# A change to a kernel

A Trainium2 kernel in Tile for eight cores. Each change is traced through the code before it is run; then its result is given, and at the end why.

## The inputs

From the reference program:

~~~python
D_MODEL = 1024
BATCH = 1
SEQ = 512
DEPTH = 1
ML_HEADS = 4
ML_HEAD_DIM = 128
ML_WIDTH = ML_HEADS * ML_HEAD_DIM
ML_CHUNK = 128
CONV_WIDTH = 4
ATT_Q_HEADS = 8
ATT_KV_HEADS = 2
ATT_HEAD_DIM = 64
ATT_WIDTH = ATT_Q_HEADS * ATT_HEAD_DIM
ATT_KV_WIDTH = ATT_KV_HEADS * ATT_HEAD_DIM
WINDOW = 128
ROPE_THETA = 10000.0
D_MIX = ML_WIDTH + ATT_WIDTH
COL_SIZES = (2 * ML_WIDTH, ML_WIDTH, ML_WIDTH, ML_HEADS, ML_HEADS, ATT_WIDTH, ATT_KV_WIDTH, ATT_KV_WIDTH)
SPLIT_POINTS = tuple(sum(COL_SIZES[:i + 1]) for i in range(len(COL_SIZES) - 1))
D_IN_PROJ = sum(COL_SIZES)
N_GROUPS = 4
EXPERTS_PER_GROUP = 8
N_EXPERTS = N_GROUPS * EXPERTS_PER_GROUP
TOP_K_INNER = 2
D_EXPERT = 256
LN_EPS = 1e-5
ALPHA = (2.0 * DEPTH) ** 0.25
BETA = (8.0 * DEPTH) ** -0.25
kernel_name = "hymba_mlstm_swa_hiermoe_deepnorm"
~~~

The reference program's inputs, by name, type and shape, before any split over the cores:

~~~text
x: bfloat16 [1, 512, 1024]
w_in: bfloat16 [1, 1024, 2824]
conv_w: bfloat16 [1, 4, 1024]
conv_b: bfloat16 [1, 1024]
mlstm_gate_bias: bfloat16 [1, 2, 4]
mlstm_norm_w: bfloat16 [1, 512]
attn_sinks: bfloat16 [1, 8]
w_out: bfloat16 [1, 1024, 1024]
ln1_w: bfloat16 [1, 1024]
ln1_b: bfloat16 [1, 1024]
w_group_router: bfloat16 [1, 1024, 4]
b_group_router: bfloat16 [1, 4]
w_expert_router: bfloat16 [1, 1024, 32]
b_expert_router: bfloat16 [1, 32]
w_exp_gate: bfloat16 [1, 32, 1024, 256]
w_exp_up: bfloat16 [1, 32, 1024, 256]
w_exp_down: bfloat16 [1, 32, 256, 1024]
ln2_w: bfloat16 [1, 1024]
ln2_b: bfloat16 [1, 1024]
~~~

## The kernel

This version passes the check below. Parts that the changes do not touch are left out, as marked.

~~~python
import math
import ml_dtypes
import numpy as np
import concourse.bass as bass
from concourse import mybir
from concourse.libnrt import PhysicalAddress
from concourse.replica_groups import get_dma_mask_from_physical, logical_to_physical_core_id
AL = mybir.AluOpType
AF = mybir.ActivationFunctionType
BF = mybir.dt.bfloat16
F32 = mybir.dt.float32
ALPHA = 2.0 ** 0.25
EPS = 1e-5
CAP = 64
EXT = 32
GROUPS = [list(range(8))]
def input_shard_spec():
    e = ("core_a", "core_b", "hbm")
    return {
        "w_exp_gate": (None, e, None, None),
        "w_exp_up": (None, e, None, None),
        "w_exp_down": (None, e, None, None),
    }
def _constants():
    ident = np.eye(128, dtype=np.float32)
    rot = np.zeros((128, 128), np.float32)
    for m in range(128):
        if m % 64 < 32:
            rot[m + 32, m] = -1.0
        else:
            rot[m - 32, m] = 1.0
    k, m = np.meshgrid(np.arange(128), np.arange(128), indexing="ij")
    strict = (k < m).astype(np.float32)
    fold = np.zeros((128, 4, 64), np.float32)
    for s in range(4):
        for p in range(16):
            fold[p::16, s, 16 * s + p] = 1.0
    cb = np.concatenate([ident, rot, strict, np.ones((128, 128), np.float32), fold.reshape(128, 256), np.repeat(np.eye(128, 4, dtype=np.float32), 64, 1)], 1)
    pair = 0.5 * (k % 64 == m % 64)
    iota = np.tile(np.arange(CAP, dtype=np.float32)[None] + 1, (128, 1))
    tie = np.tile(0.125 * (np.arange(32, dtype=np.float32) % 4)[None], (128, 1))
    quad = 0.25 * (k % 32 == m % 32)
    cf = np.concatenate([ident, (k <= m).astype(np.float32), pair, iota, iota + CAP, tie, quad], 1).astype(np.float32)
    hd = np.arange(128) % 32
    inv = (10000.0 ** (-np.arange(32, dtype=np.float32) / np.float32(32))).astype(np.float32)[hd]
    pos = np.arange(640, dtype=np.float32) - 128
    ang = inv[:, None] * pos[None, :]
    cs = np.stack([np.cos(ang), np.sin(ang)], 1).astype(np.float32)
    i = np.arange(64)[:, None]
    j = np.arange(192)[None, :]
    band = (j <= i + 128) & (j > i)
    am = np.zeros((8, 128, 192), np.float32)
    for c in range(8):
        ok = band & (64 * c - 128 + j >= 0)
        am[c] = np.tile(np.where(ok, 0.0, -1e9), (2, 1))
    s = np.arange(128)[:, None]
    t = np.arange(64)[None, :]
    cm = np.stack([np.where(s <= t + 64 * q, 0.0, -1e30) for q in range(2)])
    per = np.zeros((8, 128, 640), np.float32)
    for c in range(8):
        per[c, :, 0:384] = cs[:, :, 64 * c : 64 * c + 192].reshape(128, 384)
        per[c, :, 384:576] = am[c]
        per[c, :, 576:640] = cm[c % 2]
    b = ml_dtypes.bfloat16
    return cb.astype(b), cf, per.astype(b)
def kernel(tc, ins, outs):
    nc = tc.nc
    cb_, cf_, per_ = _constants()
    cb_d = nc.inline_tensor(cb_, name="kcb")
    cf_d = nc.inline_tensor(cf_, name="kcf")
    per_d = nc.inline_tensor(per_, name="kper")
    with tc.sbuf_pool(name="sb", bufs=1) as sb, tc.psum_pool(name="ps", bufs=8) as pp, tc.manual_schedule(
        engines={mybir.EngineType.PE, mybir.EngineType.SP, mybir.EngineType.Pool}
    ):
        n_names = [0]
        def T(shape, dt=BF, name=None, tag=None):
            n_names[0] += 1
            tag = tag or name or f"t{n_names[0]}"
            return sb.tile(shape, dt, name=f"{tag}_{n_names[0]}", tag=tag)
        def PS(shape=(128, 512), dt=F32, name=None):
            n_names[0] += 1
            return pp.tile(list(shape), dt, name=name or f"p{n_names[0]}", tag="bank")
        V, S, G, P = nc.vector, nc.scalar, nc.gpsimd, nc.tensor
# ... lines 84 to 88 left out
        D = nc.sync
        D.dma_start(out=x_sb[:, 0], in_=ins["x"][0, 0:128, :])
        S.dma_start(out=cb[:, 0:128], in_=cb_d[:, 0:128])
# ... lines 92 to 97 left out
        fold = cb[:, 512:768].rearrange("p (s m) -> p s m", s=4)
        identf, utri, pairm = (cf[:, 128 * q : 128 * q + 128] for q in range(3))
        tie, quadm = cf[:, 512:544], cf[:, 544:672]
        W = ins["w_in"][0].rearrange("(k p) n -> p k n", p=128)
        wgt = T([128, 8, 8], BF, "wgt")
# ... lines 103 to 109 left out
        G.dma_start(out=gball[:], in_=ins["mlstm_gate_bias"][:, :, :])
# ... lines 111 to 131 left out
        WO = ins["w_out"][0]
# ... lines 133 to 141 left out
        G.dma_start(out=sink[0:64, :], in_=ins["attn_sinks"][0, 0:4].partition_broadcast(64))
        G.dma_start(out=sink[64:128, :], in_=ins["attn_sinks"][0, 4:8].partition_broadcast(64))
        lnrow = T([128, 1024], BF, "lnrow")
        V.memset(lnrow[:], 0.0)
        for q, nm in enumerate(("ln1_w", "ln1_b", "ln2_w", "ln2_b")):
            G.dma_start(out=lnrow[q : q + 1, :], in_=ins[nm][:, :])
        wg = T([128, 4, 8, 256], BF, "wg")
        wu = T([128, 4, 8, 256], BF, "wu")
        wd = T([128, 4, 2, 1024], BF, "wd")
        eld = []
        for e in range(4):
            eld.append(D.dma_start(out=wg[:, e], in_=ins["w_exp_gate"][0, e].rearrange("(k p) n -> p k n", p=128)))
            eld.append(D.dma_start(out=wu[:, e], in_=ins["w_exp_up"][0, e].rearrange("(k p) n -> p k n", p=128)))
        for e in range(2):
            eld.append(D.dma_start(out=wd[:, e], in_=ins["w_exp_down"][0, e].rearrange("(k p) n -> p k n", p=128)))
        xT = T([128, 8, 704], BF, "xT")
        V.memset(xT[:, :, 0:128], 0.0)
        V.memset(xT[:, :, 640:704], 0.0)
        ones_r = T([1, 512], BF, "ones_r")
        V.memset(ones_r[:], 1.0)
        vaug = T([128, 4, 129], BF, "vaug")
        V.memset(vaug[:, :, 128:129], 1.0)
        onesf = T([128, 128], F32, "onesf")
        V.memset(onesf[:], 1.0)
        zrow = T([1, 512], F32, "zrow")
        V.memset(zrow[:], 0.0)
        mhalf = T([128, 2], F32, "mhalf")
        V.memset(mhalf[:], -0.5)
        ukp = T([128, 516], BF, "ukp")
        V.memset(ukp[:, 0:4], 0.0)
        snd = T([128, 8, 64], BF, "snd")
        V.memset(snd[:], 0.0)
        zero4 = T([128, 4], F32, "zero4")
        V.memset(zero4[:], 0.0)
        fa = T([128, 2, 8, 256], BF, "fa")
        G.memset(fa[:], 0.0)
        epsr = T([1, 3], F32, "epsr")
        V.memset(epsr[:], 0.0)
        V.memset(epsr[:, 1:2], EPS / ALPHA**2)
        S.preload_act_table_set("natural_log_exp_and_others")
        def warm(n, cols=512):
            if n == 0:
                return
            pf = PS()
            for _ in range(n):
                P.matmul(pf[:, 0:cols], lhsT=fill[:, 0:128], rhs=fill[:, 0:cols], start=True, stop=True, skip_group_check=True)
        def fills(bank, n):
            for _ in range(n):
                P.matmul(bank[:, 384:512], lhsT=fill[:, 0:128], rhs=fill[:, 0:128], start=True, stop=True, skip_group_check=True)
        warm(5)
        for c in range(4):
            pt = PS((128, 8, 128), BF)
            for k in range(8):
                P.transpose(pt[:, k, :], x_sb[:, c, 128 * k : 128 * k + 128], ident)
            dst = xT[:, :, 128 + 128 * c : 256 + 128 * c]
            V.tensor_copy(dst[:, 0:5], pt[:, 0:5])
            S.copy(dst[:, 5:8], pt[:, 5:8])
        iob = T([128, 2, CAP], BF, "iob")
        V.tensor_copy(iob[:], cf[:, 384:512].rearrange("p (a c) -> p a c", a=2))
        xw = T([128, 8, 192], BF, "xw")
        xq = T([128, 8, 4, 68], BF, "xq")
        V.tensor_copy(
            xq[:], xT[:, :, bass.ds(jj * 64 + 124, 512)].rearrange("p k (i t) -> p k i t", t=128)[:, :, :, 0:68]
        )
        V.tensor_copy(xw[:], xT[:, :, bass.ds(pid * 64, 192)])
        warm(2)
        V.tensor_copy(wv[:, :, 128], wgt[:, :, bass.ds(hh, 1)].squeeze(2))
        V.tensor_copy(wv[:, :, 129], wgt[:, :, bass.ds(hh + 4, 1)].squeeze(2))
        gb = T([1, 2], BF, "gb")
        V.tensor_copy(gb[:], gball[:, :, bass.ds(hh, 1)].squeeze(2))
        gates = T([128, 4, 2], F32, "gates")
        for c2 in range(2):
            pv = PS((128, 2, 130))
            for q in range(2):
                c = 2 * c2 + q
                for k in range(8):
                    P.matmul(
# ... lines 219 to 221 left out
                        start=(k == 0),
                        stop=False,
                        skip_group_check=True,
                    )
                P.matmul(pv[:, q, 128:130], lhsT=ones_r[:, 0:128], rhs=gb[:], start=False, stop=True, skip_group_check=True)
            V.tensor_copy(gates[:, 2 * c2 : 2 * c2 + 2, :], pv[:, :, 128:130])
            S.copy(vaug[:, 2 * c2 : 2 * c2 + 2, 0:128], pv[:, :, 0:128])
        gi, gf = gates[:, :, 0], gates[:, :, 1]
        ga = T([128, 4], F32, "ga")
        S.activation(ga[:], gf, AF.Abs)
        S.activation(ga[:], ga[:], AF.Exp, scale=-1.0)
        S.activation(ga[:], ga[:], AF.Ln, bias=1.0)
        gt = T([1, 4], F32, "gt")
        S.activation(gt[:], ga[0:1, :], AF.Tanh)
        lf = T([128, 4], F32, "lf")
        V.scalar_tensor_tensor(lf[:], gf, 0.0, ga[:], AL.min, AL.subtract)
        lfs = T([128, 4], F32, "lfs")
        V.tensor_tensor_scan(lfs[:], lf[:], zero4[:], 0.0, AL.add, AL.add)
        pr = PS((128, 16), BF)
        P.transpose(pr[:, 0:9], rows[:, :], ident[0:9, 0:9])
# ... lines 242 to 250 left out
        G.dma_start(out=wr[:, :, 0:4], in_=ins["w_group_router"][0].rearrange("(k p) n -> p k n", p=128))
        G.dma_start(out=wr[:, :, 4:36], in_=ins["w_expert_router"][0].rearrange("(k p) n -> p k n", p=128))
        G.dma_start(out=brow[:, 0:4], in_=ins["b_group_router"][:, :])
        G.dma_start(out=brow[:, 4:36], in_=ins["b_expert_router"][:, :])
# ... lines 255 to 264 left out
        for t in range(4):
            P.matmul(pkc[:], lhsT=diag[:, 4 + t], rhs=ukp[:, 1 + t : 513 + t], start=(t == 0), stop=False)
        P.matmul(pkc[:], lhsT=cbias[0:1, 1], rhs=ones_r[:], start=False, stop=True)
        kT = T([128, 512], BF, "kT")
        tk = T([128, 512], F32, "tk")
        S.activation(tk[:], pkc[:], AF.Tanh, scale=0.5)
        V.scalar_tensor_tensor(kT[:], tk[:], 1.0, pkc[:], AL.add, AL.mult)
        pb = PS((128, 4))
        P.matmul(pb[:], lhsT=utri, rhs=lf[:], start=True, stop=False, skip_group_check=True)
        P.matmul(pb[:, 1:4], lhsT=onesf[:], rhs=lfs[:, 0:3], start=False, stop=True, skip_group_check=True)
        bsb = T([128, 4], F32, "bsb")
        g4 = T([128, 4], F32, "g4")
        gbias = T([128, 4], F32, "gbias")
        V.tensor_tensor(g4[:], gi, pb[:], AL.subtract)
        V.tensor_scalar_mul(bsb[:], pb[:], -1.0)
        LC = math.log(0.25 * 128.0 ** -0.5)
# ... lines 281 to 321 left out
        qkr = T([128, 448], BF, "qkr")
        def rope_mul(out, src, tab):
            t3 = cs[:, tab, 128:192].unsqueeze(1).to_broadcast([128, 4, 64])
            V.tensor_tensor(out[:, 0:256].rearrange("p (q t) -> p q t", t=64), src[:, 0:256].rearrange("p (q t) -> p q t", t=64), t3, AL.mult)
            V.tensor_tensor(out[:, 256:448], src[:, 256:448], cs[:, tab, :], AL.mult)
        rope_mul(r1, qk, 0)
        rope_mul(r2, prot, 1)
        qkr_op = V.tensor_tensor(qkr[:], r1[:], r2[:], AL.add)
        sync = mybir.DependencyInfo(mybir.DependencyClass.Sync, mybir.DependencyReason.DATA)
        tc.add_manual_dep(mrow_op.ins, qkr_op.ins.name, sync, reason="the attention scores wait for the other")
        pqc = PS((128, 4, 64))
        for t in range(4):
            P.matmul(pqc[:], lhsT=diag[:, t], rhs=uq[:, :, 1 + t : 65 + t], start=(t == 0), stop=False)
        P.matmul(pqc[:], lhsT=cbias[0:1, 0], rhs=ones_r[:, 0:256], start=False, stop=True)
        qT = T([128, 4, 64], BF, "qT")
        tq = T([128, 4, 64], F32, "tq")
        S.activation(tq[:], pqc[:], AF.Tanh, scale=0.5)
        V.scalar_tensor_tensor(qT[:], tq[:], 1.0, pqc[:], AL.add, AL.mult)
        pab = [PS(), PS()]
        pa = [b[:, 0:384].rearrange("p (a t) -> p a t", a=2) for b in pab]
        fills(pab[0], 5)
        for p in range(4):
            for u in range(2):
                r = slice(64 * u, 64 * u + 64)
                P.matmul(pa[p // 2][r, p % 2], lhsT=qkr[r, 64 * p : 64 * p + 64], rhs=qkr[r, 256:448], start=True, stop=False, skip_group_check=True, tile_position=(64 * u, 64 * u))
            P.matmul(pa[p // 2][:, p % 2], lhsT=ident, rhs=amask, start=False, stop=True, skip_group_check=True)
        fills(pab[1], 5)
        segs = [(0, 0, 256), (0, 256, 192), (1, 0, 128), (1, 128, 64)]
        pE = [PS(), PS()]
        esb = T([128, 2, 448], F32, "esb")
        for c, (bk, o, n) in enumerate(segs):
            P.matmul(pE[bk][:, o : o + n], lhsT=ones_r[:, 0:128], rhs=nmq[:, c:4, :], start=True, stop=False, skip_group_check=True)
            P.matmul(pE[bk][:, o : o + 64], lhsT=ident, rhs=cmask, start=False, stop=True, skip_group_check=True)
        for c, (bk, o, n) in enumerate(segs):
            S.activation(esb[:, bk, o : o + n], pE[bk][:, o : o + n], AF.Exp, bias=gbias[:, c : c + 1])
# ... lines 357 to 364 left out
        esk = T([128, 4], F32, "esk")
        esk_op = V.tensor_tensor(esk[:], nmx[:], sink[:], AL.add)
        pS = [PS(), PS()]
        wsb = T([128, 2, 448], BF, "wsb")
# ... lines 369 to 371 left out
        tc.add_manual_dep(w0_op.ins, esk_op.ins.name, sync, reason="the exponentials are waited for")
        wsb_op = V.tensor_tensor(wsb[:, 1, 0:192], esb[:, 1, 0:192], pS[1][:, 0:192], AL.mult)
        pog = PS((128, 4, 64))
        for k in range(8):
            P.matmul(pog[:], lhsT=wo[:, k, :], rhs=xq[:, k, :, 4:68], start=(k == 0), stop=(k == 7))
        og = T([128, 4, 64], F32, "og")
        S.activation(og[:], pog[:], AF.Tanh, scale=0.5)
        og_op = V.tensor_scalar(og[:], og[:], 1.0, nwh[:], AL.add, AL.mult)
        tc.add_manual_dep(og_op.ins, wsb_op.ins.name, sync, reason="the weights are waited for")
        S.activation(esk[:], esk[:], AF.Exp)
# ... lines 382 to 385 left out
        for u in range(2):
            P.matmul(
# ... lines 388 to 390 left out
                start=True,
                stop=False,
                skip_group_check=True,
                tile_position=(0, 64 * u),
            )
        for ip in range(2):
            P.matmul(pm[:, ip : ip + 1], lhsT=nmq[:, 2 * ip : 2 * ip + 2, :], rhs=ones_r[:, 0:1], start=False, stop=True, skip_group_check=True)
        em = T([128, 2], F32, "em")
        em_op = S.activation(em[:], pm, AF.Exp)
        for p in range(4):
            e_op = S.activation(pr_sb[:, p], pa[p // 2][:, p % 2], AF.Exp, bias=nmx[:, p : p + 1], scale=0.125, accum_out=ssum[:, p : p + 1])
            if p == 2:
                tc.add_manual_dep(e_op.ins, em_op.ins.name, sync, reason="the denominators are waited for")
# ... lines 404 to 418 left out
        with tc.collective(replica_groups=GROUPS, shared_outs=[rcv[:]], sems=1) as cc:
# ... lines 420 to 427 left out
            V.scalar_tensor_tensor(dd[:], pn[:, :, 128], -1.0, em[:], AL.mult, AL.max)
            V.bn_stats(st6[:, 0], pn[:, 0, 0:128])
            V.tensor_tensor(dd[:], dd[:], pn[:, :, 128], AL.max)
            V.bn_stats(st6[:, 1], pn[:, 1, 0:128])
            V.scalar_tensor_tensor(dd[:], dd[:], EPS, dd[:], AL.mult, AL.mult)
            for ip in range(2):
                V.bn_aggr(mv[:, ip], st6[:, ip])
            V.tensor_tensor(dd[:], dd[:], mv[:, :, 1], AL.add)
            rr = T([128, 2], F32, "rr")
            G.tensor_tensor(rr[:], dd[:], mhalf[:], AL.pow)
            wrs = T([128, 2, 8, 36], F32, "wrs", tag="esb")
            for u in range(2):
                G.tensor_tensor(wrs[:, u], wr[:], lnc[:, :, u : u + 1].to_broadcast([128, 8, 36]), AL.mult)
            V.scalar_tensor_tensor(ssum[:], ssum[:], ALPHA, esk[:], AL.mult, AL.add)
            rs = T([128, 4], F32, "rs")
            V.reciprocal(rs[:], ssum[:])
# ... lines 444 to 447 left out
            for ip in range(2):
                h_op = V.tensor_scalar(hb[:, ip], pn[:, ip, 0:128], mv[:, ip, 0:1], rr[:, ip : ip + 1], AL.subtract, AL.mult)
                tc.add_manual_dep(h_op.ins, p_op.ins.name, sync, reason="the probabilities fill the wait for the norm")
            lnp = T([128, 2, 512], BF, "lnp")
            lnq = T([128, 2, 256], BF, "lnq")
            for q in range(4):
                pl_ = PS()
                w_ = 64 if q < 2 else 32
                for n in range(128 // w_):
# ... lines 457 to 464 left out
                    )
                S.copy(lnp[:, q] if q < 2 else lnq[:, q - 2], pl_[:, 0 : 8 * w_])
            pt1 = PS((128, 4, 128), BF)
            pt2 = PS((64, 4, 128), BF)
# ... lines 469 to 475 left out
            snd4 = snd[:].rearrange("p (i j) t -> p i j t", j=2)
            snd_op = V.tensor_tensor(snd4[:, :, bass.ds(jj, 1), :].squeeze(2), pht[:], og[:], AL.mult)
            (sem,) = cc.sems
            inc = cc.remote_dma_broadcast_einops(rcv[:], snd[:], remote_sem=sem, rearrange="R p S f -> S p R f")
# ... lines 480 to 482 left out
        with tc.collective(replica_groups=GROUPS, shared_outs=[xg[:], cg[:]], sems=4) as cc:
            ptA = T([128, 4, 128], BF, "ptA")
            ptB = T([64, 4, 128], BF, "ptB")
            V.tensor_copy(ptA[:], pt1[:])
            S.copy(ptB[:], pt2[:])
            py = PS()
            P.matmul(py[:], lhsT=ident, rhs=xo[:], start=True, stop=False, skip_group_check=True)
            po = PS((128, 4, 64))
            rs2 = [slice(64 * u, 64 * u + 64) for u in range(2)]
            for u, r in enumerate(rs2):
                P.matmul(po[r], lhsT=av[:, 0, r], rhs=ptA[:, :, r], start=True, stop=False, skip_group_check=True, tile_position=(0, 64 * u))
            for u, r in enumerate(rs2):
                P.matmul(po[r], lhsT=av[0:64, 1, r], rhs=ptB[:, :, r], start=False, stop=True, skip_group_check=True, tile_position=(0, 64 * u))
            aT = T([128, 4, 64], BF, "aT")
            aT_op = V.tensor_copy(aT[:], po[:])
            def oproj(k, f, first, last):
                for n in range(2):
                    P.matmul(
                        py[64 * n : 64 * n + 64, :],
                        lhsT=f,
                        rhs=wout[:, k, 512 * n : 512 * n + 512],
                        start=first,
                        stop=last,
                        skip_group_check=True,
                        tile_position=(0, 64 * n),
                    )
            for q in range(4):
                oproj(4 + q, aT[:, q], False, False)
            mT = T([128, 4, 64], BF, "mT")
            rc4 = rcv[:].rearrange("p (h j) t -> p h j t", j=2)
            mT_op = V.tensor_tensor(mT[:], rc4[:, :, 0, :], rc4[:, :, 1, :], AL.add)
            for q in range(4):
                oproj(q, mT[:, q], False, q == 3)
            def norm_stats(psum):
                s6 = T([128, 6], F32, "s6")
                first = V.bn_stats(s6[:], psum)
                m4 = T([128, 4], F32, "m4")
                V.bn_aggr(m4[:, 0:2], s6[:])
                V.scalar_tensor_tensor(m4[:, 1:2], m4[:, 0:1], m4[:, 0:1], m4[:, 1:2], AL.mult, AL.add)
                last = V.tensor_scalar_mul(m4[:, 2:3], m4[:, 0:1], -1.0)
                return m4, first, last
            def norm_scale(psum, m4, mean, w, tag):
                mu = PS((128, 3))
                P.matmul(mu[:], lhsT=onesf[0:1, :], rhs=epsr[:], start=True, stop=False)
                P.matmul(mu[:], lhsT=mean, rhs=m4[:, 0:3], start=False, stop=True)
                v = T([128, 1], F32, "v")
                V.tensor_scalar(v[:], mu[:, 0:1], mu[:, 2:3], mu[:, 1:2], AL.mult, AL.add)
                rs_ = T([128, 1], F32, "rs_")
                G.tensor_tensor(rs_[:], v[:], mhalf[:, 0:1], AL.pow)
                a = T([128, w.shape[-1]], F32, "a", tag=tag)
                V.scalar_tensor_tensor(a[:], psum, mu[:, 0:1], w, AL.subtract, AL.mult)
                return mu, rs_, a
            def norm_apply(scaled, b, out):
                return V.scalar_tensor_tensor(out, scaled[2][:], scaled[1][:], b, AL.mult, AL.add)
            wrh = T([128, 2, 8, 36], BF, "wrh", tag="wsb")
            w_op = V.tensor_copy(wrh[:, 0], wrs[:, 0])
            tc.add_manual_dep(w_op.ins, aT_op.ins.name, sync, reason="the out projection waits for the other")
            w_op = V.tensor_tensor(wrh[:, 1], wrs[:, 0], wrh[:, 0], AL.subtract)
            tc.add_manual_dep(w_op.ins, mT_op.ins.name, sync, reason="the out projection waits for the other")
            wsum = T([128, 2, 36], F32, "wsum")
            s_op = V.reduce_sum(wsum[:], wrs[:].rearrange("p u k n -> p u n k"), mybir.AxisListType.X)
            tc.add_manual_dep(s_op.ins, mT_op.ins.name, sync, reason="the out projection waits for the other")
            m4 = norm_stats(py[:])[0]
            zb = T([128, 512], BF, "zb", tag="r1")
            S.copy(zb[:], py[:])
            pc = PS((64, 2, 36))
            P.matmul(pc[:], lhsT=onesf[:, 0:64], rhs=wsum[:], start=True, stop=False, skip_group_check=True)
            P.matmul(pc[:, 1], lhsT=ones_r[:, 0:64], rhs=brow[:], start=False, stop=True, skip_group_check=True)
            warm(3)
            cwb = T([64, 2, 36], F32, "cwb")
            S.copy(cwb[:], pc[:])
            x1 = T([128, 512], BF, "x1")
            sc = norm_scale(py[:], m4, pairm, lnp[:, 0], "tk")
            px = PS((128, 4, 128), BF)
            for t in range(4):
                P.transpose(px[:, t], zb[:, 128 * t : 128 * t + 128], ident)
            zT = T([128, 4, 128], BF, "zT", tag="r2")
            S.copy(zT[:], px[:])
            pl = PS((64, 36))
            L = T([64, 36], F32, "L")
            for n in range(2):
                for t in range(4):
                    for u in range(2):
                        P.matmul(
                            pl[:],
                            lhsT=zT[:, t, 64 * n : 64 * n + 64],
                            rhs=wrh[:, u, 4 * n + t, :],
                            start=(n == 0 and t == 0 and u == 0),
                            stop=(n == 1 and t == 3 and u == 1),
                        )
            t36 = T([64, 36], F32, "t36")
            V.scalar_tensor_tensor(t36[:], cwb[:, 0], sc[0][0:64, 2:3], pl[:], AL.mult, AL.add)
            norm_apply(sc, lnp[:, 1], x1[:])
            V.scalar_tensor_tensor(L[:], t36[:], sc[1][0:64], cwb[:, 1], AL.mult, AL.add)
            warm(6)
            parts = ((0, 0, 512), (1, 0, 256), (1, 256, 512))
            xinc = []
            def send_x(n, lo, hi):
                xinc.append(
                    cc.remote_dma_broadcast_einops(
                        xg[:, :, 512 * n + lo : 512 * n + hi],
                        x1[64 * n : 64 * n + 64, lo:hi],
                        remote_sem=cc.sems[len(xinc)],
                        repeat="R (s p) f -> S (R p) s f",
                        sizes={"s": 4},
                    )
                )
            send_x(*parts[0])
            send_x(*parts[1])
            gm = T([64, 1], F32, "gm")
            V.reduce_max(gm[:], L[:, 0:4], mybir.AxisListType.X)
            pen = T([64, 4], F32, "pen")
            V.tensor_scalar(pen[:], L[:, 0:4], gm[:], -1e30, AL.is_lt, AL.mult)
            ngm = T([64, 1], F32, "ngm")
            V.tensor_scalar_mul(ngm[:], gm[:], -1.0)
            eg = T([64, 4], F32, "eg")
            gs = T([64, 1], F32, "gs")
            S.activation(eg[:], L[:, 0:4], AF.Exp, bias=ngm[:], accum_out=gs[:])
            Em = T([64, 32], F32, "Em")
            V.tensor_tensor(
                Em[:].rearrange("p (g e) -> p g e", e=8),
                L[:, 4:36].rearrange("p (g e) -> p g e", e=8),
                pen[:].unsqueeze(2).to_broadcast([64, 4, 8]),
                AL.add,
            )
            top = T([64, 8], F32, "top")
# ... lines 609 to 629 left out
        for q, (a_, b_) in enumerate(zip(eld, eld[3:])):
            tc.add_manual_dep(b_.ins, a_.ins.name, sync, reason="three loads in flight")
        tc.add_manual_dep(eld[3].ins, snd_op.ins.name, sync, reason="behind the mixer exchange")
        tc.add_manual_dep(eld[7].ins, msk_op.ins.name, sync, reason="behind the router's exchange")
        def gather_banks():
            pg = [PS((128, 2, 256)) for _ in range(4)]
            for b in pg:
                P.matmul(b[:], lhsT=fill[:, 0:128], rhs=fill[:], start=True, stop=False, skip_group_check=True)
            return pg
        banks = gather_banks()
        warm(2)
        prk = PS((128, 4, 4))
        P.matmul(prk[:], lhsT=strict, rhs=msk[:], start=True, stop=False, skip_group_check=True)
        for s in range(3):
            P.matmul(
                prk[:, s + 1 : 4],
                lhsT=ones_b,
                rhs=msk[:, s : s + 1, :].to_broadcast([128, 3 - s, 4]),
                start=False,
                stop=(s == 2),
                skip_group_check=True,
# ... lines 651 to 654 left out
        valb = T([128, 4, 4], BF, "valb")
        V.scalar_tensor_tensor(valb[:], prk[:], 1.0, msk[:], AL.add, AL.mult)
        V.scalar_tensor_tensor(val[:], prk[:], 1.0, msk[:], AL.add, AL.mult)
        ma = T([128, 4, 32], BF, "ma")
        V.tensor_single_scalar(ma[:], cg[:], 0.0, AL.is_gt)
        pcn = PS((128, 128))
        P.matmul(pcn[:], lhsT=ones_b, rhs=ma[:], start=True, stop=True)
        def gather(sel, xe, pg):
            for s, d in [(s, d) for s in range(4) for d in range(6)] + [(s, d) for s in range(4) for d in (6, 7)]:
                P.matmul(pg[d // 2][:, d % 2], lhsT=xg[:, s, 128 * d : 128 * d + 128], rhs=sel[:, s], start=False, stop=(s == 3 and d % 2 == 1), skip_group_check=True)
            for d2 in range(4):
                if d2 % 2 == 0:
                    V.tensor_copy(xe[:, 2 * d2 : 2 * d2 + 2], pg[d2][:])
                else:
                    S.copy(xe[:, 2 * d2 : 2 * d2 + 2], pg[d2][:])
        def slot_select():
            sel = T([128, 4, 4, CAP], BF, "sel", tag="mrow")
            for s in range(4):
                V.tensor_tensor(
                    sel[:, s],
                    iob[:, 0:1].to_broadcast([128, 4, CAP]),
                    valb[:, s].unsqueeze(2).to_broadcast([128, 4, CAP]),
                    AL.is_equal,
                )
            return sel
        def slot_transpose(sel):
            selT = T([128, 2, 512], BF, "selT", tag="zrow")
            for st in range(2):
# ... lines 683 to 694 left out
            for u in range(2):
                V.tensor_scalar_mul(wsl[64 * u : 64 * u + 64, :], pw[64 * u : 64 * u + 64, :, u], 0.5 / ALPHA)
            return selT, wsl
        def gate_up(blocks, tag, w=CAP):
            nb = len(blocks)
            hT = T([128, nb, 2, w], BF, "hT" + tag)
# ... lines 701 to 713 left out
            th = T([128, nb, 2, w], F32, "th" + tag)
            S.activation(th[:], pgu[:, 0], AF.Tanh, scale=0.5)
            V.scalar_tensor_tensor(th[:], th[:], 1.0, pgu[:, 0], AL.add, AL.mult)
            V.tensor_tensor(hT[:], th[:], pgu[:, 1], AL.mult)
            return hT
        def expert_pair(xe, st):
            es_ = (2 * st, 2 * st + 1)
            return gate_up([(wg[:, e], wu[:, e], xe[:, :, 64 * e : 64 * e + 64]) for e in es_], str(st))
        def down_pair(hT, wsl, osb, st):
            for n in range(2):
                pd = PS()
                for ft in range(2):
                    for u in range(2):
                        P.matmul(
                            pd[64 * u : 64 * u + 64, :],
                            lhsT=hT[:, u, ft, :],
                            rhs=wd[:, 2 * st + u, ft, 512 * n : 512 * n + 512],
                            start=(ft == 0),
                            stop=(ft == 1),
                            skip_group_check=True,
                            tile_position=(0, 64 * u),
                        )
                if n == 0:
                    V.tensor_scalar_mul(osb[:, st, 0:512], pd[:], wsl[:, st : st + 1])
                else:
                    S.activation(osb[:, st, 512:1024], pd[:], AF.Copy, scale=wsl[:, st : st + 1])
        def scatter(selT, osb, n, s):
            pyy = PS()
            for st in range(2):
                P.matmul(
                    pyy[:],
                    lhsT=selT[:, st, 128 * s : 128 * s + 128],
                    rhs=osb[:, st, 512 * n : 512 * n + 512],
                    start=(st == 0),
                    stop=(st == 1),
                    skip_group_check=True,
                )
            return pyy
        sel = slot_select()
        xe = T([128, 8, 256], BF, "xe")
        gather(sel, xe, banks)
        cnt = T([128, 32], F32, "cnt")
        V.reduce_sum(cnt[:], pcn[:].rearrange("p (s e) -> p e s", e=32), mybir.AxisListType.X)
        cnt2 = T([128, 32], F32, "cnt2")
        V.tensor_tensor(cnt2[:], cnt[:], tie, AL.add)
        cmx = T([128, 8], F32, "cmx")
        V.reduce_max(cmx[:], cnt2[:].rearrange("p (c e) -> p c e", e=4), mybir.AxisListType.X)
        oha = T([128, 8, 4], F32, "oha")
        V.tensor_tensor(oha[:], cnt2[:].rearrange("p (c e) -> p c e", e=4), cmx[:].unsqueeze(2).to_broadcast([128, 8, 4]), AL.is_ge)
        oh = T([128, 4], F32, "oh")
        V.tensor_copy(oh[:], oha[:, bass.ds(pid, 1), :].squeeze(1))
        ohi = T([1, 4], F32, "ohi")
        V.scalar_tensor_tensor(ohi[:], tie[0:1, 0:4], 8.0, oh[0:1, :], AL.mult, AL.mult)
        eidx = T([1, 1], mybir.dt.int32, "eidx")
        with nc.allow_low_precision("small exact integer"):
            V.reduce_sum(eidx[:], ohi[:], mybir.AxisListType.X)
        ev = nc.values_load(eidx[0:1, 0:1], engines=[mybir.EngineType.SP], min_val=0, max_val=3)
        wg5 = T([128, 8, 256], BF, "wg5", tag="xT")
        wu5 = T([128, 8, 256], BF, "wu5", tag="xq")
        wd5 = T([128, 2, 1024], BF, "wd5")
        def extra_load(t_, nm):
            D.dma_start(out=t_[:], in_=ins[nm][0, bass.ds(ev, 1)].rearrange("e (k p) n -> p (e k) n", p=128))
        extra_load(wg5, "w_exp_gate")
        extra_load(wu5, "w_exp_up")
        for e in range(2, 4):
            D.dma_start(out=wd[:, e], in_=ins["w_exp_down"][0, e].rearrange("(k p) n -> p k n", p=128))
        extra_load(wd5, "w_exp_down")
        ohb = oh[:].unsqueeze(1).to_broadcast([128, 4, 4])
        vo = T([128, 4, 4], F32, "vo")
        val5 = T([128, 4], BF, "val5")
        V.tensor_tensor(vo[:], val[:], ohb, AL.mult)
        with nc.allow_low_precision("one nonzero term"):
            V.reduce_sum(val5[:], vo[:], mybir.AxisListType.X)
# ... lines 787 to 799 left out
        rem = T([1, 32], F32, "rem")
        V.scalar_tensor_tensor(rem[:], oha[0:1].rearrange("p c e -> p (c e)"), -float(EXT), cnt[0:1, :], AL.mult, AL.add)
        rmx = T([1, 1], F32, "rmx")
        V.reduce_max(rmx[:], rem[:], mybir.AxisListType.X)
        stp = T([1, 8], F32, "stp")
        V.tensor_scalar(stp[:], cf[0:1, 384:392], -1.0, float(CAP), AL.add, AL.mult)
        V.tensor_single_scalar(stp[:], stp[:], rmx[:], AL.is_lt)
        nblk = T([1, 1], mybir.dt.int32, "nblk")
# ... lines 808 to 849 left out
        for s2 in range(2):
            pyy = [PS() for _ in range(4)]
            def scatter_extra():
                for q in range(4):
                    r = slice(32 * q, 32 * q + 32)
                    P.matmul(
                        pyy[q][:],
                        lhsT=selT5[r, 256 * s2 + 128 * (q // 2) : 256 * s2 + 128 * (q // 2) + 128],
                        rhs=osb5[r, :],
                        start=(s2 == 1),
                        stop=(s2 == 0),
                        skip_group_check=True,
                        tile_position=(32 * q, 0),
                    )
# ... lines 864 to 878 left out
            for s in range(2):
                V.tensor_copy(ys[:, 2 * s2 + s, 0:512], pyy[2 * s][:])
                S.copy(ys[:, 2 * s2 + s, 512:1024], pyy[2 * s + 1][:])
        def fold_half(h, partials):
            z = PS((128, 256))
            for q in range(4):
                P.matmul(
                    z[32 * q : 32 * q + 32, :],
                    lhsT=ident[:, 64 * (q // 2) + 32 * h : 64 * (q // 2) + 32 * h + 32],
                    rhs=x1[:, 256 * (q % 2) : 256 * (q % 2) + 256],
                    start=True,
                    stop=False,
                    skip_group_check=True,
                    tile_position=(0, 32 * q),
                )
            for part in partials:
                for s in (2 * h, 2 * h + 1):
                    for q in range(4):
                        P.matmul(
                            z[32 * q : 32 * q + 32, :],
                            lhsT=fold[:, s, 32 * h : 32 * h + 32],
                            rhs=part[:, s, 256 * q : 256 * q + 256],
                            start=False,
                            stop=(s % 2 == 1 and part is partials[-1]),
                            skip_group_check=True,
                            tile_position=(0, 32 * q),
                        )
            return z
        def to_rank0(cc, sem, buf):
            inc = 0
            for arm in tc.SwitchCoreId([mybir.EngineType.Pool], n=128):
                base = arm.logical - arm.logical % 8
                phys = [logical_to_physical_core_id(base + r, arm.node_id_4) for r in range(8)]
                masks = [get_dma_mask_from_physical(phys[r], phys[0]) for r in range(8)]
                r = arm.logical % 8
                if r == 0:
                    cc.wait_inc(sem, sum(bin(m).count("1") for m in masks[1:]), acquire=[buf])
                else:
                    to = PhysicalAddress.from_phys(phys[0])
                    cc.remote_dma(
                        buf[:, r], buf[:, 0], remote_sem=sem, pid=to.pnc, routing_id=to.rid, dma_engine_mask=masks[r]
                    )
        def store(h, buf):
            o = outs[0][0].rearrange("(r h p) (q f) -> h q p r f", r=8, h=2, q=4)[h]
            for q in range(4):
                (D if q % 2 == 0 else S).dma_start(out=o[q], in_=buf[32 * q : 32 * q + 32])
        with tc.collective(replica_groups=GROUPS, shared_outs=[yr[:], fa[:]], sems=6) as cc:
            incs = []
            for t in range(4):
                incs.append(
                    cc.remote_dma_broadcast_einops(
                        yr[:, t : t + 1], ys[:, t : t + 1], remote_sem=cc.sems[t], rearrange="R (S p) s f -> S (R p) s f", sizes={"S": 8}
                    )
                )
            def arrived(h):
                for t in (2 * h, 2 * h + 1):
                    cc.wait_inc(cc.sems[t], incs[t], acquire=[yr[:, t : t + 1]])
            arrived(0)
            z0 = fold_half(0, [yr])
            sc0 = norm_scale(z0[:], norm_stats(z0[:])[0], quadm, lnq[:, 0], "tq")
            arrived(1)
            z1 = fold_half(1, [yr])
            m1, _, m1_op = norm_stats(z1[:])
            fin0 = norm_apply(sc0, lnq[:, 1], fa[:, 0, 0])
            tc.add_manual_dep(fin0.ins, m1_op.ins.name, sync, reason="the last half's chain is the longer one")
            to_rank0(cc, cc.sems[4], fa[:, 0])
            sc1 = norm_scale(z1[:], m1, quadm, lnq[:, 0], "og")
            norm_apply(sc1, lnq[:, 1], fa[:, 1, 0])
            to_rank0(cc, cc.sems[5], fa[:, 1])
        for h in range(2):
            store(h, fa[:, h])
        with tc.If(nr > 1):
            extra = T([128, 2, 4, 1024], BF, "extra", tag="wout")
            ysx, yrx = extra[:, 0], extra[:, 1]
            V.memset(ysx, 0.0)
            V.scalar_tensor_tensor(val[:], ohb, -float(EXT), val[:], AL.mult, AL.add)
            with tc.For_i(1, nr):
                V.tensor_scalar_add(val[:], val[:], -float(CAP))
                V.tensor_copy(valb[:], val[:])
                sel = slot_select()
                gather(sel, xe, gather_banks())
                selT, wsl = slot_transpose(sel)
                for st in range(2):
                    hT = expert_pair(xe, st)
                    down_pair(hT, wsl, osb, st)
                for n in range(2):
                    for s in range(4):
                        pyy = scatter(selT, osb, n, s)
                        V.tensor_tensor(ysx[:, s, 512 * n : 512 * n + 512], ysx[:, s, 512 * n : 512 * n + 512], pyy[:], AL.add)
            with tc.collective(replica_groups=GROUPS, shared_outs=[yrx], sems=1) as cc:
                (sem,) = cc.sems
                inc = cc.remote_dma_broadcast_einops(yrx, ysx, remote_sem=sem, rearrange="R (S p) s f -> S (R p) s f", sizes={"S": 8})
                cc.wait_inc(sem, inc, acquire=[yrx])
            with tc.collective(replica_groups=GROUPS, shared_outs=[fa[:]], sems=2) as cc:
                for h in range(2):
                    fin = T([128, 256], BF, f"fin{h}")
                    z = fold_half(h, [yr, yrx])
                    norm_apply(norm_scale(z[:], norm_stats(z[:])[0], quadm, lnq[:, 0], "tq"), lnq[:, 1], fin[:])
                    inc = cc.remote_dma_broadcast_einops(fa[:, h], fin[:], remote_sem=cc.sems[h], repeat="R p f -> S p R f")
                    cc.wait_inc(cc.sems[h], inc, acquire=[fa[:, h]])
            for h in range(2):
                store(h, fa[:, h])
~~~

## The check

Each version is built for the chip and then run in the instruction-level simulator with its race detector on. The run must end, and the outputs must be finite and agree with the reference within bounds. A version can fail by a data race, a semaphore race, a deadlock, NaN or inf, wrong values, a read of memory that it has not written, or a refusal by the build. The simulator fills memory that was never written with NaN and refuses most reads of bytes that still belong to an earlier tile. Tile gives a tile its slot at its first write; tiles of one tag take their slots in the order in which the code first writes them, while other ready work may be reordered; a deadlock over slots is found when the kernel is built.

## Change 1, to the kernel above

~~~diff
--- before.py
+++ after.py
@@ -36,10 +36,10 @@
         for p in range(16):
             fold[p::16, s, 16 * s + p] = 1.0
     cb = np.concatenate([ident, rot, strict, np.ones((128, 128), np.float32), fold.reshape(128, 256), np.repeat(np.eye(128, 4, dtype=np.float32), 64, 1)], 1)
-    pair = 0.5 * (k % 64 == m % 64)
+    pair = 0.25 * (k % 64 == m % 64)
     iota = np.tile(np.arange(CAP, dtype=np.float32)[None] + 1, (128, 1))
     tie = np.tile(0.125 * (np.arange(32, dtype=np.float32) % 4)[None], (128, 1))
-    quad = 0.25 * (k % 32 == m % 32)
+    quad = 0.125 * (k % 32 == m % 32)
     cf = np.concatenate([ident, (k <= m).astype(np.float32), pair, iota, iota + CAP, tie, quad], 1).astype(np.float32)
     hd = np.arange(128) % 32
     inv = (10000.0 ** (-np.arange(32, dtype=np.float32) / np.float32(32))).astype(np.float32)[hd]
@@ -175,7 +175,9 @@
         V.memset(zero4[:], 0.0)
         fa = T([128, 2, 8, 256], BF, "fa")
         G.memset(fa[:], 0.0)
-        epsr = T([1, 3], F32, "epsr")
+        nones = T([128, 64], F32, "nones")
+        V.memset(nones[:], -1.0)
+        epsr = T([1, 2], F32, "epsr")
         V.memset(epsr[:], 0.0)
         V.memset(epsr[:, 1:2], EPS / ALPHA**2)
         S.preload_act_table_set("natural_log_exp_and_others")
@@ -514,21 +516,27 @@
             for q in range(4):
                 oproj(q, mT[:, q], False, q == 3)
             def norm_stats(psum):
-                s6 = T([128, 6], F32, "s6")
-                first = V.bn_stats(s6[:], psum)
-                m4 = T([128, 4], F32, "m4")
-                V.bn_aggr(m4[:, 0:2], s6[:])
-                V.scalar_tensor_tensor(m4[:, 1:2], m4[:, 0:1], m4[:, 0:1], m4[:, 1:2], AL.mult, AL.add)
-                last = V.tensor_scalar_mul(m4[:, 2:3], m4[:, 0:1], -1.0)
-                return m4, first, last
-            def norm_scale(psum, m4, mean, w, tag):
-                mu = PS((128, 3))
-                P.matmul(mu[:], lhsT=onesf[0:1, :], rhs=epsr[:], start=True, stop=False)
-                P.matmul(mu[:], lhsT=mean, rhs=m4[:, 0:3], start=False, stop=True)
+                s6 = T([128, 2, 3], F32, "s6")
+                first = V.bn_stats(s6[:].rearrange("p a b -> p (a b)"), psum)
+                sq = T([128, 2], F32, "sq")
+                last = V.tensor_tensor(sq[:], s6[:, :, 1], s6[:, :, 1], AL.mult)
+                return (s6, sq), first, last
+            def norm_scale(psum, stats, mean, w, tag):
+                s6, sq = stats
+                mean2 = T([128, 128], F32, "mean2")
+                S.activation(mean2[:], mean, AF.Copy, scale=2.0 / w.shape[-1])
+                mu = PS((128, 2))
+                P.matmul(mu[:], lhsT=onesf[0:1, :], rhs=epsr[:], start=True, stop=False, skip_group_check=True)
+                for p in range(2):
+                    P.matmul(mu[:, 0:1], lhsT=mean, rhs=s6[:, p, 1:2], start=False, stop=False, skip_group_check=True)
+                for p in range(2):
+                    P.matmul(mu[:, 1:2], lhsT=mean2[:], rhs=s6[:, p, 2:3], start=False, stop=False, skip_group_check=True)
+                for p in range(2):
+                    P.matmul(mu[:, 1:2], lhsT=mean, rhs=sq[:, p : p + 1], start=False, stop=(p == 1), skip_group_check=True)
                 v = T([128, 1], F32, "v")
-                V.tensor_scalar(v[:], mu[:, 0:1], mu[:, 2:3], mu[:, 1:2], AL.mult, AL.add)
+                V.tensor_scalar(v[:], mu[:, 0:1], mu[:, 0:1], mu[:, 1:2], AL.mult, AL.subtract)
                 rs_ = T([128, 1], F32, "rs_")
-                G.tensor_tensor(rs_[:], v[:], mhalf[:, 0:1], AL.pow)
+                G.tensor_scalar(rs_[:], v[:], -1.0, -0.5, AL.mult, AL.pow)
                 a = T([128, w.shape[-1]], F32, "a", tag=tag)
                 V.scalar_tensor_tensor(a[:], psum, mu[:, 0:1], w, AL.subtract, AL.mult)
                 return mu, rs_, a
@@ -546,7 +554,8 @@
             zb = T([128, 512], BF, "zb", tag="r1")
             S.copy(zb[:], py[:])
             pc = PS((64, 2, 36))
-            P.matmul(pc[:], lhsT=onesf[:, 0:64], rhs=wsum[:], start=True, stop=False, skip_group_check=True)
+            P.matmul(pc[:, 0], lhsT=nones[:], rhs=wsum[:, 0], start=True, stop=True, skip_group_check=True)
+            P.matmul(pc[:, 1], lhsT=onesf[:, 0:64], rhs=wsum[:, 1], start=True, stop=False, skip_group_check=True)
             P.matmul(pc[:, 1], lhsT=ones_r[:, 0:64], rhs=brow[:], start=False, stop=True, skip_group_check=True)
             warm(3)
             cwb = T([64, 2, 36], F32, "cwb")
@@ -571,7 +580,7 @@
                             stop=(n == 1 and t == 3 and u == 1),
                         )
             t36 = T([64, 36], F32, "t36")
-            V.scalar_tensor_tensor(t36[:], cwb[:, 0], sc[0][0:64, 2:3], pl[:], AL.mult, AL.add)
+            V.scalar_tensor_tensor(t36[:], cwb[:, 0], sc[0][0:64, 0:1], pl[:], AL.mult, AL.add)
             norm_apply(sc, lnp[:, 1], x1[:])
             V.scalar_tensor_tensor(L[:], t36[:], sc[1][0:64], cwb[:, 1], AL.mult, AL.add)
             warm(6)
~~~

### Trace

1. Hunks in order.
 - Constants: `pair` goes from 0.5 to 0.25 and `quad` from 0.25 to 0.125. These are the fp32 columns of `cf` named `pairm` and `quadm`; the layout is unchanged.
 - Setup: new tile `nones` [128, 64] F32 of -1.0; `epsr` shrinks to [1, 2].
 - `norm_stats`: `s6` becomes [128, 2, 3], a new `sq` [128, 2] replaces `m4`, and `bn_aggr` goes.
 - `norm_scale`: new tile `mean2` [128, 128] written by ScalarE; `mu` becomes [128, 2] in one PSUM bank, with seven matmuls. `v` is negated and the power moves to `G.tensor_scalar`.
 - `pc`: one matmul is split in two, with -1 weights for plane 0.
 - `t36`: the scalar moves from `mu` column 2 to column 0.

2. Means. `V.bn_stats(s6..., psum)` leaves two triples of three values. The new code takes index 1 as a mean and index 2 as a count-weighted variance, for halves of w/2 elements. Does column 0 still give the mean? For `py`, a token lies on partitions m and m+64, 512 values each, so there are four means of 256 values. `pairm` sums the two partitions with 0.25 and the `p` loop adds both halves, so the weight is 4 × 0.25 = 1. For `z`, a token lies on four partitions of 256 values, giving eight means of 128, and 8 × 0.125 = 1. Column 0 is right for both.

3. Second moment. `mean2` is `mean` times `2.0 / w.shape[-1]`. For `lnp[:, 0]`, w is 512, so 0.25 × 2/512 = 1/1024; for `lnq[:, 0]`, w is 256, so 0.125 × 2/256 = 1/1024. The sum of the weighted variances over 1024 is the variance within the pieces. The `sq` matmuls add the average of the squared means, weight 0.25 or 0.125 each, which equals 256/1024 and 128/1024. The total is E[x²], and `epsr[:, 1:2]` adds EPS/ALPHA². The Trainium skill does not say what the six outputs hold; the reading as weighted variance is consistent with counts of w/2 and with every factor chosen here.

4. Sign of the variance. `v` is `mu0 * mu0 - mu1`, that is -(var + eps). Could a negative base reach the power? `G.tensor_scalar(rs_[:], v[:], -1.0, -0.5, AL.mult, AL.pow)` first multiplies by -1, so the base is var + eps, positive for normal rows. The old expression was mean × (-mean) + E[x²] + eps, the same quantity. Both operands are SBUF tiles, so GpSimd meets no PSUM.

5. Operands of `v`. The tensor input is `mu[:, 0:1]` in PSUM, with `mu[:, 0:1]` and `mu[:, 1:2]` as pointer scalars. The Trainium skill allows one PSUM tensor input on VectorE and says pointer scalars do not count; both scalars are F32, as one shared dtype requires. `sq` reads two SBUF inputs from partition 0, one quadrant, so the held-input hang has no A instruction there.

6. Accumulation in `mu`. The first matmul, K=1, has `start=True` over both columns: it clears the bank's bits, writes 0 and eps, and sets the bits of columns 0 and 1 in all four quadrants. The six others have `start=False`, so each adds. First trip: column 0 gets `s6[:, 0, 1:2]`; the middle ones add `s6[:, p, 2:3]` to column 1; the last adds `sq[:, 1:2]`. Only column 1 gets a stop. Does that leave column 0 unfinished? `last_mm` has no observable effect per the Trainium skill, and `skip_group_check=True` is on all seven. The K=1 matmul uses row 0, inside the rows of the later 128-row ones, so no disjoint row tiles run together.

7. Readers of `mu`. `v`, `a`, and `t36` read columns 0 and 1 only. The one printed read of column 2, in `t36`, was moved. No index beyond the new width is left.

8. Slots. `s6`, `sq`, `mean2`, `v` and `rs_` have one buffer each per tag. For the last norms the order is stats0, scale0, stats1, `fin0`, scale1. `s6` of z1 waits for the six matmuls of scale0, which wait only for `s6`, `sq` and `mean2` of z0. `fin0` waits for `m1_op`, now the `sq` write of z1, and reads `rs_` and `a` of z0, both done earlier in code; `rs_` of scale1 comes after `fin0`. Is there a circle, since PE keeps code order? PE reaches fold_half(1) after scale0's matmuls, and `mean2` of scale1 waits for matmuls already ahead in PE's order. No circle closes.

9. `mean2` in the other callers. The first call copies `pairm`, later ones `quadm`, each into a fresh tile written whole before its matmuls read it. In the `tc.If` arm both trips of `h` pass `norm_stats(z[:])[0]`, now the tuple that `s6, sq = stats` unpacks. `m1, _, m1_op` still unpacks three. ScalarE reads SBUF and writes SBUF here; `Copy` is filler in every table set.

10. `pc`. Plane 0 is written with `start=True, stop=True`, then plane 1 with `start=True`. The second start clears the bits of plane 0 but not its data, and nothing adds to plane 0 later. The `brow` matmul adds where plane 1's bits were just set. Plane 0 now holds -Σw, and `t36` is -Σw × mean + pl, equal to the old Σw × (-mean) + pl. `nones` is written whole by `V.memset` and its [128, 64] matches the 64 output rows.

11. Space. `mean2` adds 512 bytes, `nones` 256, `sq` 8, per partition, less 16 for `m4`; under 1 KiB, and the total cannot be formed with left-out lines. PSUM keeps one bank for `mu`.

12. Left-out lines: other uses of `pairm`, `quadm` or `epsr` there are unseen, and gate_up and slot_transpose are partly left out; no printed line needs them. The riskiest new access is column 1 of `mu`, whose factor rests on the layout of `s6`; the 1/1024 sums of step 3 close it, and the whole-column eps matmul closes its start. The forecast is that the change keeps the result and passes.

Verdict before the run: it passes the check (chance of passing: 87 in 100).

### Result

The version was refused by the build.

~~~text
AssertionError: tensor_scalar on nc.gpsimd: op0=mult and op1=pow must each be one of bypass, add, subtract, mult, max, min, is_equal, is_gt, is_ge, is_le, is_lt, the Pool engine's TENSOR_SCALAR op set (neuron-cc: NCC_IXCG966 "Instruction engine check failed (Pool)"; a bit-vector op pair is a Vector-engine-only form there, NCC_IBIR766). not_equal and the bit-vector ops run on nc.vector.tensor_scalar; divide, pow, mod and abs_max on neither engine's tensor_scalar
~~~

## Trying a fix

The message refuses a `tensor_scalar` on `nc.gpsimd` with op0 mult and op1 pow: pow is outside the Pool engine's `TENSOR_SCALAR` set, and on neither engine's `tensor_scalar`. Only the new line `G.tensor_scalar(rs_[:], v[:], -1.0, -0.5, AL.mult, AL.pow)` matches. The change put it there because `v` now holds mu0 * mu0 - mu1, which is -(var + eps), so the sign had to turn before the power. A repair can supply the positive base by an allowed operation and take the power as before. Moving the line to VectorE would not help. The old form, `G.tensor_tensor` with `mhalf`, was accepted and is still used for `rr`. A VectorE multiply of `v` by -1.0 before it keeps the two-column `mu`. No other printed line calls `G.tensor_scalar`.

~~~diff
--- before.py
+++ after.py
@@ -537,5 +537,6 @@
                 V.tensor_scalar(v[:], mu[:, 0:1], mu[:, 0:1], mu[:, 1:2], AL.mult, AL.subtract)
                 rs_ = T([128, 1], F32, "rs_")
-                G.tensor_scalar(rs_[:], v[:], -1.0, -0.5, AL.mult, AL.pow)
+                V.tensor_scalar_mul(v[:], v[:], -1.0)
+                G.tensor_tensor(rs_[:], v[:], mhalf[:, 0:1], AL.pow)
                 a = T([128, w.shape[-1]], F32, "a", tag=tag)
                 V.scalar_tensor_tensor(a[:], psum, mu[:, 0:1], w, AL.subtract, AL.mult)
~~~

The refused form is gone, and both replacements use forms already built in this kernel. The base becomes var + eps, positive, and Tile orders the in-place multiply between the write of `v` and the Pool read. No tile or byte is added. The remaining risk is a second fault hidden by the refusal: the layout of `s6`, the narrow fp32 matmuls, or the space for `mean2` and `nones`. The weights recount correctly, so a pass is likely. Chance of passing: 86 in 100.

The patched version passed the check.

The run confirms that the build accepts the power as a Pool `tensor_tensor` and that the patched version passes; it was not run on a chip. The patch cures the fault: the base is still negated, now by a separate VectorE instruction. It gives up only the fusion of negation and power in one Pool instruction. The two-column `mu`, `mean2`, `nones` and the new statistics stay. No other printed place needs mending.

## Why change 1 failed

The deciding rule is in the build's message: an instruction form has its own set of ALU operations for each engine, and one operation outside that set is enough for a refusal. Before the change the variance came out positive by way of the third column of `mu`, so the power needed no negation in front of it. It stood in a two-tensor Pool instruction whose exponent was the constant tile `mhalf`, a form that the build accepts.

On a chip. The build refuses this version, so no program exists and nothing reaches a chip.

The trace in hindsight. Step 4 went wrong. It asked only whether the base of the power is positive and the same quantity as before, and whether GpSimd meets PSUM ("Both operands are SBUF tiles, so GpSimd meets no PSUM"). Whether `AL.pow` is legal in a Pool `tensor_scalar` was assumed.

The printed code held a warning. The passing kernel has a constant tile `mhalf`, filled by `V.memset(mhalf[:], -0.5)`, and takes both printed powers as `G.tensor_tensor(..., AL.pow)`. A tile kept for a constant exponent suggests that the immediate form might not be open; the set itself is in the message.

Two smaller slips. Step 7 calls the read in `t36` the one printed read of column 2, but the old `v` line read `mu[:, 2:3]` too, and it was also changed. Step 8 lets `s6` wait for six matmuls: four read `s6`, two read `sq`, and the `sq` product reads `s6` as well. Neither alters the verdict.

The patched version keeps every factor of steps 2 and 3 and passed, which agrees with the trace's reading of `s6`. No second fault showed.

To carry over. When a change moves an operation to another instruction form or to another engine, here `pow` from Pool `tensor_tensor` to Pool `tensor_scalar`, check each ALU operation against the set of the new form, beside operands and memory. A constant tile that an immediate would replace is a reason to look.
